# A change to a kernel

A Trainium2 kernel in raw Bass. Each change is traced through the code before it is run; then its result is given, and at the end why.

## The inputs

From the reference program:

~~~python
D_MODEL = 1024
BATCH = 1
SEQ = 256
DEPTH = 2
HEAD_DIM = 64
N_DIFF_HEADS = 4
DIFF_V_DIM = 2 * HEAD_DIM
DIFF_QK = N_DIFF_HEADS * 2 * HEAD_DIM
DIFF_WIDTH = N_DIFF_HEADS * DIFF_V_DIM
N_FOX_HEADS = 8
FOX_WIDTH = N_FOX_HEADS * HEAD_DIM
N_BUCKETS = 32
MAX_DISTANCE = 128
Q_BLOCK = 128
N_KEYS = 128
N_EXPERTS = N_KEYS * N_KEYS
PEER_HEADS = 8
PEER_TOPK = 16
PEER_QDIM = 256
PEER_HALF = PEER_QDIM // 2
TOKEN_BLOCK = 128
EPS = 1e-6
IN_SIZES = (DIFF_QK, DIFF_QK, DIFF_WIDTH, FOX_WIDTH, FOX_WIDTH, FOX_WIDTH, N_FOX_HEADS, D_MODEL, D_MODEL)
IN_WIDTH = sum(IN_SIZES)
CTX_LEN = 256
GRID_W = 64
N_MOD = 9
D_FF = 2816
FNET_GROUPS = 4
FNET_GROUP_DIM = 128
FNET_DIM = FNET_GROUPS * FNET_GROUP_DIM
NA_HEADS = 8
NA_HEAD_DIM = 64
NA_DIM = NA_HEADS * NA_HEAD_DIM
NA_KH = 8
NA_KW = 16
AB_IN_DIM = FNET_DIM + 3 * NA_DIM
AB_OUT_DIM = FNET_DIM + NA_DIM
MLA_HEADS = 8
MLA_NOPE = 128
MLA_ROPE = 64
MLA_V = 128
MLA_Q_RANK = 384
MLA_KV_RANK = 128
ROPE_BASE = 10000.0
def setup_inputs(seed=0):
    out = dict(first_inputs(seed))
    for name, value in second_inputs(seed + 1).items():
        if name != "x":
            out[name + "_2"] = value
    return out
def setup_inputs(seed=0):
    import zlib
    import numpy as np
    out = dict(_drawn_inputs(seed))
    spreads = {}
    factors = {'b_forget': 2.676,
     'diff_subln_g': 4.432,
     'norm2_g': 6.366,
     'final_norm_g': 2.815,
     'norm_g_2': 8.0,
     'ab_rpb_2': 8.0,
     'mla_g_q_2': 8.0,
     'mla_g_kv_2': 26.296,
     'final_g_2': 7.883}
    for name, (base, spread) in spreads.items():
        noise = np.random.default_rng([zlib.crc32(name.encode()), seed]).standard_normal(out[name].shape)
        drawn = base * np.exp(spread * noise) if base else spread * noise
        out[name] = __import__('jax').numpy.asarray(drawn.astype(out[name].dtype))
    for name, factor in factors.items():
        out[name] = (out[name] * factor).astype(out[name].dtype)
    return out
~~~

## The kernel

This version passes the check below. Parts that the changes do not touch are left out, as marked.

~~~python
import math
from contextlib import ExitStack
import numpy as np
import concourse.bass as bass
from concourse import mybir
F32 = mybir.dt.float32
F32R = mybir.dt.float32r
U32 = mybir.dt.uint32
ALU = mybir.AluOpType
ACT = mybir.ActivationFunctionType
AX = mybir.AxisListType.X
P = 128
D = 1024
KD = D // P
S = 256
NB = S // P
DEPTH = 2
EPS = 1e-6
HD = 64
# ... lines 20 to 25 left out
DFF = 2816
KF = DFF // P
# ... lines 28 to 30 left out
RING = 9
SPLIT = 4
GR = 12
# ... lines 34 to 39 stand in the diff
for _L in range(DEPTH):
    PLAN += [(f"{n}{_L}", f"{n}{_L}", c, False) for n, c in (
        ("dq", 4), ("dk", 4), ("vv", 8), ("fq", 4), ("fk", 4), ("gt", 16), ("mo", 8), ("ou", 8), ("wq", 16))]
    if _L == 0:
        PLAN += [("cup0", "up00", 44, False), ("cdn0", "dn00", 22, False), ("cabi", "abi", 12, False),
                 ("cabv", "abv", 4, False), ("cabo", "abo", 8, False)]
# ... lines 46 to 53 stand in the diff
JOBS_CTX = 16
JOBS_AB = 40
JOBS_MLA = 56
def lam_init(layer):
    return 0.8 - 0.6 * math.exp(-0.3 * layer)
def last_unit(m):
    return (KF * m + KF - 1) // 8
def spread(n, early):
    halves, first = 2 * (QUADS - 2 - PEQ), 2 * (QUADS // 2 - PEQ)
    cut = early * n * first / halves
    at = [int(cut * i / first if i < first else cut + (n - cut) * (i - first) / (halves - first)) for i in range(halves)] + [n]
# ... lines 65 to 83 left out
def program(nc, io, place):
    with ExitStack() as ctx:
        sem = lambda name: ctx.enter_context(nc.semaphore(name))
        def sb(stack, name, shape, dt=F32):
            return stack.enter_context(nc.sbuf_tensor(name, shape, dt))
        bank = [ctx.enter_context(nc.psum_tensor(f"bank{i}", [P, 512], F32)) for i in range(8)]
        first, raw_before, split_before, order = {}, {}, {}, []
        n_raw = n_split = 0
        for name, src, n, split in PLAN:
# ... lines 93 to 101 left out
        n_sq, n_tok, n_tr, n_eva, n_evd, t_ready = (sem(n) for n in (
            "norm_squares", "norm_scaled", "norm_transposed", "norm_evac_act", "norm_evac_dve", "t_ready"))
# ... lines 104 to 109 left out
        a_lg, a_mt, a_ex, a_rc, a_wt, a_tr, a_cp, a_pv, a_out = (sem(n) for n in (
            "att_logits", "att_max", "att_exp", "att_recip", "att_weights", "att_transposed", "att_copied",
            "att_values", "att_out"))
# ... lines 113 to 123 left out
        ab_ev, ab_v, ab_f1, ab_f1c, ab_f2, ab_y = (sem(n) for n in (
# ... lines 125 to 127 left out
        keep = {n: sb(ctx, n + "_sb", list(io[n].shape)) for n in (
            "ident", "half", "ada_b", "norm_g", "ones", "cdft", "tdft", "mla_gkv")}
        ident, half, ones = keep["ident"], keep["half"], keep["ones"]
        stat = sb(ctx, "stat", [P, 2, 16])
        pr = sb(ctx, "att_p", [P, 2, 512])
        pt = sb(ctx, "att_pt", [P, 2, 512])
        hT = sb(ctx, "hT", [P, KD, S])
        ctxK = sb(ctx, "ctxK", [P, 4, S])
        ctxV = sb(ctx, "ctxV", [P, NB, 512])
        ckr = sb(ctx, "ckr", [P, 2, 2 * S])
        gs = sb(ctx, "gs", [P, 4, S])
        rs = sb(ctx, "rs", [P, 4, S])
# ... lines 140 to 152 stand in the diff
        cand = sb(block1, "cand", [P, TOPK * TOPK])
        topv = sb(block1, "topv", [P, 2, TOPK])
        topi = sb(block1, "topi", [P, 2, TOPK], U32)
# ... lines 156 to 225 left out
        def att_plain_max(dve, J, g, nk, lb=0):
# ... lines 227 to 231 left out
        def att_exp(act, J, g, nk, biased, lb=0):
# ... lines 233 to 241 left out
        def att_weights(dve, J, g, nk, mix=None):
# ... lines 243 to 680 left out
        def act_two_heads(act, dst, bk):
            for m in range(2):
                last = act.activation(dst[:, m, :], bk, ACT.Copy, scale=half[:, m:m + 1])
            return last
# ... lines 685 to 763 left out
        def act_ab_evac(act, t, bk, u, q, kT):
            if t < 4:
                last = act.activation(u[:, t, :], bk, ACT.Copy)
            elif t < 8:
                last = act_two_heads(act, q[:, 2 * (t - 4):2 * (t - 4) + 2, :], bk)
            else:
                last = act.activation(kT[:, t - 8, :], bk, ACT.Copy)
            last.then_inc(ab_ev, 1)
# ... lines 772 to 829 left out
        def scalar(act):
            for L in range(DEPTH):
# ... lines 832 to 902 left out
                for Q in range(PEQ, QUADS):
                    for _ in range(turns[2 * (Q - PEQ)]):
                        next(steps, None)
# ... lines 906 to 911 stand in the diff
                    for _ in range(turns[2 * (Q - PEQ) + 1]):
                        next(steps, None)
                for _ in steps:
# ... lines 915 to 918 left out
        def act_scores(act, L, h):
# ... lines 920 to 922 left out
            for b in range(NB):
                act.wait_ge(sc_mm, 16 * L + 2 * h + b + 1)
                act.activation((sc0, sc1)[b][:, h, :, :], bank[6 + b][:, 0:S].rearrange("p (c n) -> p c n", c=2), ACT.Copy,
                               scale=ss[:, 1, b:b + 1]).then_inc(sc_ev, 1)
# ... lines 927 to 1188 left out
        def vector(dve):
            for L in range(DEPTH):
# ... lines 1191 to 1280 left out
                for Q in range(QUADS):
                    now = turns[2 * (Q - PEQ):2 * (Q - PEQ) + 2] if Q >= PEQ else (0, 0)
                    dve_gather(dve, L, Q, lambda: [next(steps, None) for _ in range(now[0])],
# ... lines 1284 to 1289 stand in the diff
                    raise AssertionError("steps of the context stream are left over")
                dve_sum(dve, L, QUADS - 1)
# ... lines 1292 to 1295 left out
        NORMS = ((0, 0), (0, 1), (0, 2), (1, 0), (1, 1), (1, 2))
# ... lines 1297 to 1299 left out
        def late_loads(pool):
            pool.wait_ge(n_eva, 10)
            pool.wait_ge(n_evd, 10)
            for name in ("mla_gq", "rope", "rotm", "final_g"):
                pool.dma_start(late[name][:], io[name]).then_inc(late_in, 16)
            pool.wait_ge(sp_used, S0[0] + 3 * KF)
            pool.dma_start(na_bias[:], io["na_bias"]).then_inc(bias_in, 16)
        def store(sp):
            for k in range(KD):
                sp.wait_ge(l_a, 8 * 6 + k + 1)
                sp.dma_start(io["out"][:, k, :], h2[:, k, :]).then_inc(stored, 16)
            sp.wait_ge(stored, 16 * KD)
        def pe_lat_stat(pe, n, k):
            pe.wait_ge(l_sq, 8 * n + k + 1)
            pe.matmul(bank[6][:, 0:S], ones[:, 0, :], sqb[:, k % 4, :], start=(k == 0), stop=(k == KD - 1)).then_inc(l_st, 1)
        def act_lat_square(act, n, k):
            if n:
                act.wait_ge(l_res, 8 * (n - 1) + k + 1)
# ... lines 1318 to 1348 stand in the diff
                dve.wait_ge(sp_used, S0[FFN_NORM.index(R)] + 44 + last_unit(m) + 1)
            else:
                dve.wait_ge(sp_used, split_before["abo" if R == 1 else "mwo"] + m + 1)
            dve.scalar_tensor_tensor(out=hT[:, m, :], in0=bank[4 + m % 2][:, 0:S],
                                     scalar=mods[:, L, (3 * j + 2) * KD + m, LAT:LAT + 1], in1=hT[:, m, :], op0=ALU.mult,
                                     op1=ALU.add).then_inc(l_res, 1)
        def act_high(act, s):
            u = split_units[s]
            act.wait_ge(slot_full[u % RING], 16 * (u // RING + 1))
            if s >= SPLIT:
                act.wait_ge(sp_used, s - SPLIT + 1)
            act.activation(wr[:, s % SPLIT, :], ring[:, u % RING, :], ACT.Copy).then_inc(w_high, 1)
        def dve_low(dve, s):
            u = split_units[s]
            dve.wait_ge(w_high, s + 1)
            dve.tensor_tensor(wl[:, s % SPLIT, :], ring[:, u % RING, :], wr[:, s % SPLIT, :], ALU.subtract).then_inc(w_low, 1)
        def pe_three(pe, out, s, i, ah, al, start, stop):
            cols = slice(i * P, (i + 1) * P)
# ... lines 1367 to 1400 stand in the diff
                    m, k = (8 * d + i) // KF, (8 * d + i) % KF
                    if k == 0 and m >= 2:
                        pe.wait_ge(l_res, 8 * n + m - 1)
                    if m == 0:
                        pe.wait_ge(l_fl, KF * F + k + 1)
                    last = pe_three(pe, bank[4 + m % 2][:, 0:S], s0 + 44 + d, i, fr[:, k, :], fl[:, k, :], k == 0, k == KF - 1)
                last.then_inc(sp_used, 1)
# ... lines 1408 to 1463 stand in the diff
            half_ = slice(hh % 2 * HD, (hh % 2 + 1) * HD)
            for kb in range(4):
                vals = lab_v if kb < NB else ctxV
                last = pe.matmul(bank[4 + J % 2][half_, 0:P], vals[:, kb % NB, hh * HD:(hh + 1) * HD],
# ... lines 1468 to 1489 stand in the diff
                    if n >= 2:
                        pe.wait_ge(a_ex, J - 1)
                    for m, keys in enumerate((lab_k, ctxK)):
# ... lines 1493 to 1512 left out
            pe.wait_ge(a_out, JOBS_AB + 16)
            for st in range(8):
                if st >= 2:
                    pe.wait_ge(l_res, 8 + st - 1)
                pe.wait_ge(w_low, LAB_O + st + 1)
# ... lines 1518 to 1539 stand in the diff
                    att_exp(act, JOBS_AB + n, 1, 2 * S, True)
                if 1 <= n <= 16:
                    att_copy(act, JOBS_AB + n - 1, 4, 6)
                if n >= 2:
# ... lines 1544 to 1564 stand in the diff
                if n < 16:
                    att_biased_max(dve, JOBS_AB + n, 1, 2 * S, na_bias[:, n, :])
                    att_weights(dve, JOBS_AB + n, 1, 2 * S)
                if n >= 2:
# ... lines 1569 to 1588 stand in the diff
            last.then_inc(m_st, 1)
            pe.wait_ge(m_sq, 4)
            pe.matmul(bank[6][:, 0:S], ones[:, 2, :], sqb[:, 3, :], start=True, stop=True).then_inc(m_st, 1)
            for t in range(8):
                pe.wait_ge(w_low, M_Q + t + 1)
                if t == 0:
                    pe.wait_ge(m_cl, 3)
                    pe.wait_ge(m_ev, 4)
                if t >= 4:
                    pe.wait_ge(m_q, t - 3)
# ... lines 1599 to 1603 left out
            at = 0
# ... lines 1605 to 1629 left out
            for n in range(16 + 2):
                if n < 16:
                    J, hh = JOBS_MLA + n, n % 8
                    b = n // 8
                    pe.wait_ge(a_ex, J - 1)
                    cols = slice(b * P, (b + 1) * P)
# ... lines 1636 to 1641 left out
                if 0 <= n - 2:
                    J, hh = JOBS_MLA + n - 2, (n - 2) % 8
                    pe.wait_ge(a_cp, J + 1)
                    pe.wait_ge(a_out, J - 1)
# ... lines 1646 to 1649 left out
            pe.wait_ge(a_out, JOBS_MLA + 16)
# ... lines 1651 to 1676 stand in the diff
                act.activation(qT[:, t, :], bank[t % 4][:, :], ACT.Copy, scale=SCALE).then_inc(m_q, 1)
            for i in range(16):
                if i % 8 == 7:
                    act.wait_ge(unit_done, used("mkv", i // 8))
                else:
                    act.wait_ge(m_mm, i + 1 - i // 8)
                dst = kt[:, i, :] if i < 8 else vt[:, (i - 8) // 2, i % 2 * 512:(i % 2 + 1) * 512]
                act.activation(dst, bank[i % 4][:, :], ACT.Copy).then_inc(m_kv, 1)
            for n in range(18):
# ... lines 1686 to 1688 left out
                    att_copy(act, JOBS_MLA + n - 1, 4, 2)
# ... lines 1690 to 1716 stand in the diff
            dve.wait_ge(m_rs, 2)
            dve.scalar_tensor_tensor(out=ckr[:, 0, 0:S], in0=ckr[:, 0, 0:S], scalar=keep["mla_gkv"][:, 0:1], in1=rs[:, 2, :],
                                     op0=ALU.mult, op1=ALU.mult).then_inc(m_ap, 1)
            for t in range(8):
                dve_low(dve, M_Q + t + SPLIT)
# ... lines 1722 to 1731 stand in the diff
                    if n < 2:
                        dve.wait_ge(a_tr, JOBS_MLA + n - 1)
                    att_weights(dve, JOBS_MLA + n, 1, 2 * S)
                if n >= 2:
# ... lines 1736 to 1749 stand in the diff
            pe_ffn(pe, 2)
            pe_mla(pe)
            pe_ffn(pe, 3)
# ... lines 1753 to 1758 stand in the diff
            act_lat_ab(act)
# ... lines 1760 to 1762 left out
            act_ffn(act, 3)
# ... lines 1764 to 1769 stand in the diff
            dve_ffn(dve, 2)
            dve_mla(dve)
# ... lines 1772 to 1778 stand in the diff
        mod_step = sem("mods_step")
        n_root, n_rstd, ds_root, c_root, l_root, m_root = (sem(n) for n in (
# ... lines 1781 to 1787 stand in the diff
            "mla_roped", "mla_kv_mm", "mla_kv"))
        stored = sem("stored")
        a_or, ab_yl, m_cr, m_cl = (sem(n) for n in ("att_out_high", "fft_low", "mla_cq_high", "mla_cq_low"))
        sqb = gs
# ... lines 1792 to 1820 stand in the diff
            sync(sp)
            store(sp)
# ... lines 1823 to 1826 left out
def _tiles(w):
    K, M = w.shape
    return w.reshape(K // P, P, M // P, P).transpose(2, 1, 0, 3).reshape(M // P, P, K)
# ... lines 1830 to 1844 left out
def _layout(v):
    f = np.float32
    parts = {}
    for L in range(DEPTH):
# ... lines 1849 to 1855 left out
        for j in range(2):
            gu = np.stack([_tiles(v["ffn_w_gate_2"][L, j]), _tiles(v["ffn_w_up_2"][L, j])], 1)
            parts[f"up{L}{j}"] = gu.reshape(2 * KF, P, UW)
# ... lines 1859 to 1864 stand in the diff
    uq = v["mla_w_uq_2"][0].reshape(384, 8, 192)
    wr = np.concatenate([uq[:, :, 128:], np.zeros((384, 8, HD), f)], 2)
    uq = np.concatenate([uq[:, :, :128].reshape(384, 1024), wr.reshape(384, 1024)], 1)
# ... lines 1868 to 1870 left out
    parts["mwo"] = _tiles(v["mla_w_o_2"][0])
    place, at = {}, 0
# ... lines 1873 to 1878 stand in the diff
    io["ident"] = np.eye(P, dtype=f)
# ... lines 1880 to 1896 left out
    for L in range(DEPTH):
# ... lines 1898 to 1927 left out
    io["rope"] = np.stack([np.tile(np.cos(ang).T, (2, 1)), np.tile(np.sin(ang).T, (2, 1))], 1).astype(f)
# ... lines 1929 to 1936 left out
def kernel(**inputs):
    import concourse.bacc as bacc
    from concourse.bass_utils import run_bass_kernel_spmd
    arrays, place = _layout({k: np.asarray(v) for k, v in inputs.items()})
    nc = bacc.Bacc("TRN2", target_bir_lowering=False, num_devices=1)
    io = {n: nc.dram_tensor("in_" + n, a.shape, F32, kind="ExternalInput").ap() for n, a in arrays.items()}
    io["out"] = nc.dram_tensor("out_0", (P, KD, S), F32, kind="ExternalOutput").ap()
# ... lines 1944 to 1947 left out
~~~

## The check

Each version is built for the chip and then run in the instruction-level simulator with its race detector on. The run must end, and the outputs must be finite and agree with the reference within bounds. A version can fail by a data race, a semaphore race, a deadlock, NaN or inf, wrong values, a read of memory that it has not written, or a refusal by the build. The simulator fills memory that was never written with NaN and refuses most reads of bytes that still belong to an earlier tile. The race detector takes semaphore waits and drains, with what follows from them, as order. Queue order serves between TensorE's matmuls and transposes, except in the row-tile case below; on another engine it does not order a compute instruction's write after an earlier compute instruction's read, whatever the distance. It also counts as data races, when nothing orders them, two engines on one PSUM bank and 32-partition quadrant, reads included; two matmuls from different row tiles of one tiling mode into one bank and quadrant; and two Pool instructions in which different Q7 cores both read or both write the same 16 partitions, the cores being counted from each operand's start partition. A wait on an engine's compute instruction covers its earlier compute instructions. Most reads of SBUF or PSUM bytes last written under another tensor's name are refused, padding included.

## Change 1, to the kernel above

~~~diff
--- before.py
+++ after.py
@@ -34,6 +34,7 @@
 QUADS = NB * SLOTS // 4
 PEQ = 5
 UPS = 46
+SX = S + 2
 TAIL = 30
 LAT, CTX = 0, 1
 PLAN = []
@@ -46,8 +47,8 @@
     else:
         PLAN += [("cup1", "up01", 44, False), ("cdn1", "dn01", 22, False), ("cup2", "up10", 44, False),
                  ("cdn2", "dn10", 22, False), ("ckv", "mkr", 2, False)]
-PLAN += [("up0", "up00", 44, True), ("dn0", "dn00", 22, True), ("abi", "abi", 12, True), ("abv", "abv", 4, True),
-         ("abo", "abo", 8, True), ("up1", "up01", 44, True), ("dn1", "dn01", 22, True), ("up2", "up10", 44, True),
+PLAN += [("up0", "up00", 44, True), ("dn0", "dn00", 22, True), ("abu", "abi", 8, True), ("abt", "abt", 4, True),
+         ("abk", "abk", 4, True), ("abo", "abo", 8, True), ("up1", "up01", 44, True), ("dn1", "dn01", 22, True), ("up2", "up10", 44, True),
          ("dn2", "dn10", 22, True), ("mcq", "mcq", 3, True), ("mkr", "mkr", 2, True), ("muq", "muq", 8, True),
          ("mkv", "mkv", 2, False), ("mwo", "mwo", 8, True), ("up3", "up11", 44, True), ("dn3", "dn11", 22, True)]
 JOBS1 = (0, 24)
@@ -140,13 +141,13 @@
         mods = sb(ctx, "mods", [P, DEPTH, NMOD * KD, 2])
         gA = sb(ctx, "gA", [P, DEPTH, 3, KD, 2])
         block1 = ExitStack()
+        qkT = sb(block1, "qkT", [P, 24, S])
+        xc = sb(block1, "xc", [P, KD, S])
         x = sb(block1, "x", [P, NB, D])
         one = {n: sb(block1, n + "_sb", list(io[n].shape)) for n in (
             "norm1_g", "norm2_g", "final_norm_g", "causal", "subln_g", "lam", "b_forget", "tri", "pick", "relb", "w_ff",
             "keysT", "iota16")}
-        xc = sb(block1, "xc", [P, KD, S])
         t_tok = sb(block1, "t_tok", [P, NB, D])
-        qkT = sb(block1, "qkT", [P, 24, S])
         gring = sb(block1, "gring", [P, GR, D])
         heads = sb(block1, "heads", [P, 2 * ND, S])
         dg = sb(block1, "dg", [P, 2, 4, P])
@@ -906,6 +907,9 @@
                     act_gather(act, L, Q)
                     if Q == QUADS - 2:
                         act_norm_squares(act, z + 2, [0])
+                    if L == DEPTH - 1 and Q >= QUADS - 2:
+                        for s in range(2):
+                            act_high(act, 2 * (Q - QUADS + 2) + s)
                     if Q == QUADS - 1:
                         act_norm_evac(act, z + 2, next_gain(L), [0])
                         act.activation(stat[:, 0, 12:13], half[:, 2:3], ACT.Sqrt)
@@ -1284,6 +1288,9 @@
                                lambda: [next(steps, None) for _ in range(now[1])])
                     if Q == QUADS - 2:
                         dve_norm_scale(dve, z + 2, [0])
+                    if L == DEPTH - 1 and Q >= QUADS - 2:
+                        for s in range(2):
+                            dve_low(dve, 2 * (Q - QUADS + 2) + s)
                     if Q == QUADS - 1:
                         dve_norm_evac(dve, z + 2, next_gain(L), [0])
                 for _ in steps:
@@ -1318,31 +1325,31 @@
             if k >= 4:
                 act.wait_ge(l_st, 8 * n + k - 3)
             act.activation(sqb[:, k % 4, :], hT[:, k, :], ACT.Square).then_inc(l_sq, 1)
+        def act_lat_high(act, n, k):
+            L, j = NORMS[n]
+            if k == 0:
+                act.activation(high[n][:, :, S:SX], mods[:, L, 3 * j * KD:(3 * j + 1) * KD, :], ACT.Copy).then_inc(l_sh, 1)
+            if n:
+                act.wait_ge(l_res, 8 * (n - 1) + k + 1)
+            act.activation(high[n][:, k, 0:S], hT[:, k, :], ACT.Copy, scale=gA[:, L, j, k, LAT:LAT + 1]).then_inc(l_h, 1)
+        def dve_lat_low(dve, n, k):
+            L, j = NORMS[n]
+            if k == 0:
+                dve.wait_ge(l_sh, n + 1)
+                dve.tensor_tensor(low[n][:, :, S:SX], mods[:, L, 3 * j * KD:(3 * j + 1) * KD, :], high[n][:, :, S:SX],
+                                  ALU.subtract).then_inc(l_shl, 1)
+            dve.wait_ge(l_h, 8 * n + k + 1)
+            if n:
+                dve.wait_ge(l_res, 8 * (n - 1) + k + 1)
+            dve.scalar_tensor_tensor(out=low[n][:, k, 0:S], in0=hT[:, k, :], scalar=gA[:, L, j, k, LAT:LAT + 1],
+                                     in1=high[n][:, k, 0:S], op0=ALU.mult, op1=ALU.subtract).then_inc(l_l, 1)
         def act_lat_root(act, n):
             act.wait_ge(l_st, 8 * n + 8)
             act.activation(rs[:, 3, :], bank[6][:, 0:S], ACT.Sqrt, bias=half[:, 2:3]).then_inc(l_root, 1)
-        def act_lat_h(act, n):
-            L, j = NORMS[n]
-            act_lat_root(act, n)
-            for k in range(KD):
-                act.wait_ge(l_a, 8 * n + k + 1)
-                act.activation(hr[:, k, :], qb[:, k, :], ACT.Identity, bias=mods[:, L, 3 * j * KD + k, LAT:LAT + 1]
-                               ).then_inc(l_h, 1)
         def dve_lat_rstd(dve, n):
             dve.wait_ge(l_root, n + 1)
-            dve.reciprocal(rs[:, 0, :], rs[:, 3, :]).then_inc(l_rs, 1)
+            dve.reciprocal(rsx[:, 0:S], rs[:, 3, :]).then_inc(l_rs, 1)
             dve.wait_ge(l_rs, n + 1)
-        def dve_lat_apply(dve, n):
-            L, j = NORMS[n]
-            for k in range(KD):
-                if n:
-                    dve.wait_ge(l_l, 8 * (n - 1) + k + 1)
-                dve.scalar_tensor_tensor(out=qb[:, k, :], in0=hT[:, k, :], scalar=gA[:, L, j, k, LAT:LAT + 1],
-                                         in1=rs[:, 0, :], op0=ALU.mult, op1=ALU.mult).then_inc(l_a, 1)
-            for k in range(KD):
-                dve.wait_ge(l_h, 8 * n + k + 1)
-                dve.scalar_tensor_tensor(out=hl[:, k, :], in0=qb[:, k, :], scalar=mods[:, L, 3 * j * KD + k, LAT:LAT + 1],
-                                         in1=hr[:, k, :], op0=ALU.add, op1=ALU.subtract).then_inc(l_l, 1)
         def dve_residual(dve, R, m):
             L, j = NORMS[R]
             if R in FFN_NORM:
@@ -1367,34 +1374,40 @@
             pe.matmul(out, wr[:, s % SPLIT, cols], ah, start=start, stop=False)
             pe.matmul(out, wr[:, s % SPLIT, cols], al, start=False, stop=False)
             return pe.matmul(out, wl[:, s % SPLIT, cols], ah, start=False, stop=stop)
-        def pe_units_three(pe, n, units):
-            for u, out, free, value in units:
+        def pe_first_units(pe, n, units):
+            pe.wait_ge(l_sh, n + 1)
+            for i, (u, out) in enumerate(units):
                 pe.wait_ge(w_low, u + 1)
-                if free is not None:
-                    pe.wait_ge(free, value)
                 for k in range(KD):
                     cols = slice(k * P, (k + 1) * P)
                     pe.wait_ge(l_h, 8 * n + k + 1)
-                    pe.matmul(out, wr[:, u % SPLIT, cols], hr[:, k, :], start=(k == 0), stop=False)
-                    pe.matmul(out, wl[:, u % SPLIT, cols], hr[:, k, :], start=False, stop=False)
-            for u, out, _, _ in units:
+                    pe.matmul(out, wr[:, u % SPLIT, cols], high[n][:, k, :], start=(k == 0), stop=False)
+                    pe.matmul(out, wl[:, u % SPLIT, cols], high[n][:, k, :], start=False, stop=False)
+                if n == 0 and i >= 2:
+                    for k in range(4 * (i - 2), 4 * (i - 1)):
+                        pe_lat_stat(pe, n, k)
+                if n and i == 1:
+                    pe_lat_stat(pe, n, 7)
+            pe.wait_ge(l_shl, n + 1)
+            for u, out in units:
                 for k in range(KD):
                     pe.wait_ge(l_l, 8 * n + k + 1)
-                    last = pe.matmul(out, wr[:, u % SPLIT, k * P:(k + 1) * P], hl[:, k, :], start=False, stop=(k == KD - 1))
+                    last = pe.matmul(out, wr[:, u % SPLIT, k * P:(k + 1) * P], low[n][:, k, :], start=False, stop=(k == KD - 1))
                 last.then_inc(sp_used, 1)
-        def pe_unit_three(pe, u, out, high, low):
+        def pe_normed_unit(pe, n, u, out):
+            pe_unit_three(pe, u, out, [high[n][:, k, :] for k in range(KD)], [low[n][:, k, :] for k in range(KD)])
+        def pe_unit_three(pe, u, out, a_high, a_low):
             pe.wait_ge(w_low, u + 1)
             for k in range(KD):
-                last = pe_three(pe, out, u, k, high[k], low[k], k == 0, k == KD - 1)
+                last = pe_three(pe, out, u, k, a_high[k], a_low[k], k == 0, k == KD - 1)
             last.then_inc(sp_used, 1)
         def pe_ffn(pe, F):
             n, s0 = FFN_NORM[F], S0[F]
-            pe_units_three(pe, n, [(s0 + t, bank[2 * (t % 2) + t // 2][:, 0:S], None, 0) for t in range(4)])
+            pe_first_units(pe, n, [(s0 + t, bank[2 * (t % 2) + t // 2][:, 0:SX]) for t in range(4)])
             for t in range(4, 44):
                 m = t // 2
-                pe.wait_ge(l_f if t % 2 else l_si, KF * F + m - 1)
-                pe_unit_three(pe, s0 + t, bank[2 * (t % 2) + m % 2][:, 0:S], [hr[:, k, :] for k in range(KD)],
-                              [hl[:, k, :] for k in range(KD)])
+                pe.wait_ge(l_tu if t % 2 else l_tg, KF * F + m - 1)
+                pe_normed_unit(pe, n, s0 + t, bank[2 * (t % 2) + m % 2][:, 0:SX])
             for d in range(22):
                 pe.wait_ge(w_low, s0 + 44 + d + 1)
                 for i in range(8):
@@ -1408,56 +1421,75 @@
                 for m in range(KD):
                     if last_unit(m) + 2 == d:
                         pe_lat_stat(pe, n + 1, m)
-            for m in range(KD):
-                if last_unit(m) + 2 > 21:
-                    pe_lat_stat(pe, n + 1, m)
+            if F == 3:
+                pe_lat_stat(pe, 6, 7)
         def act_ffn(act, F):
             n, s0 = FFN_NORM[F], S0[F]
-            if F == 0:
-                for s in range(SPLIT):
-                    act_high(act, s0 + s)
-            act_lat_h(act, n)
+            def f_high(m):
+                act.wait_ge(l_f, KF * F + m + 1)
+                act.activation(fr[:, m, :], ft[:, m % 2, :], ACT.Copy).then_inc(l_fr, 1)
+            act_lat_root(act, n)
             for m in range(KF):
-                act.wait_ge(sp_used, s0 + 2 * m + 1)
+                act_high(act, s0 + 2 * m + 4)
+                act.wait_ge(l_tg, KF * F + m + 1)
                 if m >= 2:
                     act.wait_ge(l_f, KF * F + m - 1)
-                act.activation(sg[:, m % 2, :], bank[m % 2][:, 0:S], ACT.Silu).then_inc(l_si, 1)
-                act_high(act, s0 + 2 * m + 4)
+                act.activation(sg[:, m % 2, :], tg[:, m % 2, 0:S], ACT.Silu, bias=tg[:, m % 2, S:S + 1]).then_inc(l_si, 1)
+                if m:
+                    f_high(m - 1)
                 act_high(act, s0 + 2 * m + 5)
-                act.wait_ge(l_f, KF * F + m + 1)
-                act.activation(fr[:, m, :], ft[:, m % 2, :], ACT.Copy).then_inc(l_fr, 1)
+            f_high(KF - 1)
             for d in range(23):
                 if d == 2:
                     act.activation(stat[:, 0, 12:13], half[:, 2:3], ACT.Sqrt)
+                for m in range(KD):
+                    if last_unit(m) + 1 == d:
+                        if F < 3:
+                            act_lat_high(act, n + 1, m)
+                        act_lat_square(act, n + 1, m)
                 if d < (18 if F == 3 else 22):
                     act_high(act, s0 + 48 + d)
-                for m in range(KD):
-                    if last_unit(m) + 1 == d:
-                        act_lat_square(act, n + 1, m)
         def dve_ffn(dve, F):
             n, s0 = FFN_NORM[F], S0[F]
-            if F == 0:
-                for s in range(SPLIT):
-                    dve_low(dve, s0 + s)
+            def f_product(m):
+                dve.wait_ge(l_si, KF * F + m + 1)
+                dve.wait_ge(l_tu, KF * F + m + 1)
+                if m >= 2:
+                    dve.wait_ge(l_fr, KF * F + m - 1)
+                    dve.wait_ge(l_fl, KF * F + m - 1)
+                dve.scalar_tensor_tensor(out=ft[:, m % 2, :], in0=tu[:, m % 2, 0:S], scalar=tu[:, m % 2, S:S + 1],
+                                         in1=sg[:, m % 2, :], op0=ALU.add, op1=ALU.mult).then_inc(l_f, 1)
+            def f_low(m):
+                dve.wait_ge(l_fr, KF * F + m + 1)
+                dve.tensor_tensor(fl[:, m, :], ft[:, m % 2, :], fr[:, m, :], ALU.subtract).then_inc(l_fl, 1)
             dve_lat_rstd(dve, n)
-            dve_lat_apply(dve, n)
             for m in range(KF):
+                dve.wait_ge(sp_used, s0 + 2 * m + 1)
+                if m >= 2:
+                    dve.wait_ge(l_si, KF * F + m - 1)
+                dve.tensor_tensor(tg[:, m % 2, :], bank[m % 2][:, 0:SX], rsx[:, :], ALU.mult).then_inc(l_tg, 1)
+                if m:
+                    f_product(m - 1)
                 dve_low(dve, s0 + 2 * m + 4)
-                dve.wait_ge(l_si, KF * F + m + 1)
+                if m:
+                    f_low(m - 1)
                 dve.wait_ge(sp_used, s0 + 2 * m + 2)
                 if m >= 2:
-                    dve.wait_ge(l_fr, KF * F + m - 1)
-                dve.tensor_tensor(ft[:, m % 2, :], sg[:, m % 2, :], bank[2 + m % 2][:, 0:S], ALU.mult).then_inc(l_f, 1)
+                    dve.wait_ge(l_f, KF * F + m - 1)
+                dve.tensor_tensor(tu[:, m % 2, :], bank[2 + m % 2][:, 0:SX], rsx[:, :], ALU.mult).then_inc(l_tu, 1)
                 dve_low(dve, s0 + 2 * m + 5)
-                dve.wait_ge(l_fr, KF * F + m + 1)
-                dve.tensor_tensor(fl[:, m, :], ft[:, m % 2, :], fr[:, m, :], ALU.subtract).then_inc(l_fl, 1)
+            f_product(KF - 1)
+            f_low(KF - 1)
             for d in range(23):
+                ready = [m for m in range(KD) if last_unit(m) + 1 == d]
+                for m in ready:
+                    dve_residual(dve, n, m)
                 if d < (18 if F == 3 else 22):
                     dve_low(dve, s0 + 48 + d)
-                for m in range(KD):
-                    if last_unit(m) + 1 == d:
-                        dve_residual(dve, n, m)
-        LAB_U, LAB_V, LAB_O = (split_before[n] for n in ("abi", "abv", "abo"))
+                if F < 3:
+                    for m in ready:
+                        dve_lat_low(dve, n + 1, m)
+        LAB_U, LAB_O = (split_before[n] for n in ("abu", "abo"))
         def pe_lat_values(pe, J, hh):
             pe.wait_ge(a_cp, J + 1)
             pe.wait_ge(a_out, J - 1)
@@ -1468,22 +1500,16 @@
                                  pt[:, J % 2, kb * P:(kb + 1) * P], start=(kb == 0), stop=(kb == 3))
             last.then_inc(a_pv, 1)
         def pe_lat_ab(pe):
-            pe_units_three(pe, 1, [(LAB_U + t, bank[t][:, 0:S], None, 0) for t in range(4)])
-            for t in range(4, 12):
-                pe.wait_ge(ab_ev, 12 + t - 3)
-                pe_unit_three(pe, LAB_U + t, bank[t % 4][:, 0:S], [hr[:, k, :] for k in range(KD)], [hl[:, k, :] for k in range(KD)])
-            for i in range(4):
-                pe.wait_ge(w_low, LAB_V + i + 1)
-                at = (LAB_V + i) % SPLIT
-                for kk in range(2):
-                    k, cols = 2 * i + kk, slice(kk * 512, (kk + 1) * 512)
-                    for b in range(NB):
-                        toks = slice(b * P, (b + 1) * P)
-                        pe.matmul(bank[4 + b][:, :], hr[:, k, toks], wr[:, at, cols], start=(k == 0), stop=False)
-                        pe.matmul(bank[4 + b][:, :], hr[:, k, toks], wl[:, at, cols], start=False, stop=False)
-                        last = pe.matmul(bank[4 + b][:, :], hl[:, k, toks], wr[:, at, cols], start=False, stop=(k == KD - 1))
-                last.then_inc(sp_used, 1)
-            pe.wait_ge(ab_ev, 24)
+            pe_first_units(pe, 1, [(LAB_U + t, bank[t][:, 0:SX]) for t in range(4)])
+            for t in range(4, 16):
+                pe.wait_ge(ab_t, t - 3)
+                pe_normed_unit(pe, 1, LAB_U + t, bank[t % 4][:, 0:SX])
+            pe.wait_ge(ab_ev, 12 + 12)
+            for b in range(NB):
+                for c in range(4):
+                    last = pe.transpose(bank[4 + b][:, c * P:(c + 1) * P], lab_vT[:, c, b * P:(b + 1) * P], ident[:])
+                last.then_inc(ab_vt, 1)
+            pe.wait_ge(ab_ev, 12 + 16)
             for n in range(16 + 2):
                 if n < 16:
                     J, b, hh = JOBS_AB + n, n // 8, n % 8
@@ -1518,22 +1544,29 @@
                 for i, k in enumerate((4, 5, 6, 7, 0, 1, 2, 3)):
                     if st == 0 and k < 4:
                         pe.wait_ge(ab_yl, k + 1)
-                    hi, lo = (yr[:, k, :], yl[:, k, :]) if k < 4 else (hr[:, k - 4, :], hl[:, k - 4, :])
+                    hi, lo = (yr[:, k, 0:S], yl[:, k, 0:S]) if k < 4 else (hr1[:, k - 4, 0:S], hl1[:, k - 4, 0:S])
                     last = pe_three(pe, bank[4 + st % 2][:, 0:S], LAB_O + st, k, hi, lo, i == 0, i == KD - 1)
                 last.then_inc(sp_used, 1)
                 if st >= 2:
                     pe_lat_stat(pe, 2, st - 2)
             pe_lat_stat(pe, 2, 6)
-            pe_lat_stat(pe, 2, 7)
         def act_lat_ab(act):
-            act_lat_h(act, 1)
-            for t in range(12):
-                act.wait_ge(sp_used, LAB_U + t + 1)
-                act_ab_evac(act, t, bank[t % 4][:, 0:S], lab_u, lab_q, lab_k)
+            act_lat_root(act, 1)
+            for t in range(16):
                 act_high(act, LAB_U + t + SPLIT)
-            for i in range(4):
-                act_high(act, LAB_V + i + SPLIT)
+                act.wait_ge(ab_t, t + 1)
+                src, shift = tg[:, t % 2, 0:S], tg[:, t % 2, S:S + 1]
+                if 4 <= t < 8:
+                    whole = pt[:, t % 2, 0:S]
+                    act.activation(whole, src, ACT.Identity, bias=shift).then_inc(ab_qt, 1)
+                    act.wait_ge(ab_qt, t - 3)
+                    last = act_two_heads(act, lab_q[:, 2 * (t - 4):2 * (t - 4) + 2, :], whole)
+                else:
+                    dst = lab_u[:, t, :] if t < 4 else lab_vT[:, t - 8, :] if t < 12 else lab_k[:, t - 12, :]
+                    last = act.activation(dst, src, ACT.Identity, bias=shift)
+                last.then_inc(ab_ev, 1)
             for b in range(NB):
+                act.wait_ge(ab_vt, b + 1)
                 act.activation(lab_v[:, b, :], bank[4 + b][:, :], ACT.Copy).then_inc(ab_v, 1)
             for n in range(18):
                 if n < 16:
@@ -1544,21 +1577,25 @@
                     J, hh, toks = JOBS_AB + n - 2, (n - 2) % 8, slice((n - 2) // 8 * P, ((n - 2) // 8 + 1) * P)
                     half_ = slice(hh % 2 * HD, (hh % 2 + 1) * HD)
                     act.wait_ge(a_pv, J + 1)
-                    act.activation(hr[half_, hh // 2, toks], bank[4 + J % 2][half_, 0:P], ACT.Copy).then_inc(a_or, 1)
+                    act.activation(hr1[half_, hh // 2, toks], bank[4 + J % 2][half_, 0:P], ACT.Copy).then_inc(a_or, 1)
             for g in range(6):
                 if g < 4:
                     act_fft_channels(act, 1, g)
                 if g >= 2:
                     act.wait_ge(ab_f2, 4 + g - 1)
-                    act.activation(yr[:, g - 2, :], bank[6 + g % 2][:, 0:S], ACT.Copy).then_inc(ab_y, 1)
+                    act.activation(yr[:, g - 2, 0:S], bank[6 + g % 2][:, 0:S], ACT.Copy).then_inc(ab_y, 1)
             act.activation(stat[:, 0, 12:13], half[:, 2:3], ACT.Sqrt)
             for st in range(8):
+                act_lat_high(act, 2, st)
+                act_lat_square(act, 2, st)
                 act_high(act, LAB_O + st + SPLIT)
-                act_lat_square(act, 2, st)
         def dve_lat_ab(dve):
             dve_lat_rstd(dve, 1)
-            dve_lat_apply(dve, 1)
             for t in range(16):
+                dve.wait_ge(sp_used, LAB_U + t + 1)
+                if t >= 2:
+                    dve.wait_ge(ab_ev, 12 + t - 1)
+                dve.tensor_tensor(tg[:, t % 2, :], bank[t % 4][:, 0:SX], rsx[:, :], ALU.mult).then_inc(ab_t, 1)
                 dve_low(dve, LAB_U + t + SPLIT)
             dve.wait_ge(bias_in, 16)
             for n in range(18):
@@ -1569,20 +1606,21 @@
                     J, hh, toks = JOBS_AB + n - 2, (n - 2) % 8, slice((n - 2) // 8 * P, ((n - 2) // 8 + 1) * P)
                     half_ = slice(hh % 2 * HD, (hh % 2 + 1) * HD)
                     dve.wait_ge(a_or, n - 1)
-                    dve.tensor_tensor(hl[half_, hh // 2, toks], bank[4 + J % 2][half_, 0:P], hr[half_, hh // 2, toks],
+                    dve.tensor_tensor(hl1[half_, hh // 2, toks], bank[4 + J % 2][half_, 0:P], hr1[half_, hh // 2, toks],
                                       ALU.subtract).then_inc(a_out, 1)
             for g in range(4):
                 dve.wait_ge(ab_y, 4 + g + 1)
-                dve.tensor_tensor(yl[:, g, :], bank[6 + g % 2][:, 0:S], yr[:, g, :], ALU.subtract).then_inc(ab_yl, 1)
+                dve.tensor_tensor(yl[:, g, 0:S], bank[6 + g % 2][:, 0:S], yr[:, g, 0:S], ALU.subtract).then_inc(ab_yl, 1)
             for st in range(8):
+                dve_residual(dve, 1, st)
                 dve_low(dve, LAB_O + st + SPLIT)
-                dve_residual(dve, 1, st)
+                dve_lat_low(dve, 2, st)
         SCALE = (P + HD) ** -0.5
         M_Z, M_Q, M_O = (split_before[n] for n in ("mcq", "muq", "mwo"))
         def pe_mla(pe):
             pe.wait_ge(late_in, 64)
-            pe_units_three(pe, 4, [(M_Z + t, bank[t][:, 0:S], None, 0) for t in range(4)])
-            pe_unit_three(pe, M_Z + 4, bank[4][:, 0:S], [hr[:, k, :] for k in range(KD)], [hl[:, k, :] for k in range(KD)])
+            pe_first_units(pe, 4, [(M_Z + t, bank[t][:, 0:SX]) for t in range(4)])
+            pe_normed_unit(pe, 4, M_Z + 4, bank[4][:, 0:SX])
             for k in range(3):
                 pe.wait_ge(m_sq, k + 1)
                 last = pe.matmul(bank[5][:, 0:S], ones[:, 1, :], sqb[:, k, :], start=(k == 0), stop=(k == 2))
@@ -1651,26 +1689,27 @@
             for st in range(8):
                 if st >= 2:
                     pe.wait_ge(l_res, 32 + st - 1)
-                pe_unit_three(pe, M_O + st, bank[4 + st % 2][:, 0:S], [hr[:, k, :] for k in range(KD)], [hl[:, k, :] for k in range(KD)])
+                pe_unit_three(pe, M_O + st, bank[4 + st % 2][:, 0:S], [hr1[:, k, 0:S] for k in range(KD)],
+                              [hl1[:, k, 0:S] for k in range(KD)])
                 if st >= 2:
                     pe_lat_stat(pe, 5, st - 2)
             pe_lat_stat(pe, 5, 6)
-            pe_lat_stat(pe, 5, 7)
         def act_mla(act):
-            act_lat_h(act, 4)
+            act_lat_root(act, 4)
             for t in range(5):
-                act.wait_ge(sp_used, M_Z + t + 1)
-                dst = qb[:, t, :] if t < 3 else ckr[:, t - 3, 0:S]
-                act.activation(dst, bank[t][:, 0:S], ACT.Copy).then_inc(m_ev, 1)
+                act_high(act, M_Z + t + SPLIT)
+                act.wait_ge(m_t, t + 1)
+                dst = cq[:, t, :] if t < 3 else ckr[:, t - 3, 0:S]
+                last = act.activation(dst, tg[:, t % 2, 0:S], ACT.Identity, bias=tg[:, t % 2, S:S + 1])
                 if t < 4:
-                    act.activation(sqb[:, t, :], bank[t][:, 0:S], ACT.Square).then_inc(m_sq, 1)
-                act_high(act, M_Z + t + SPLIT)
+                    last = act.activation(sqb[:, t, :], tg[:, t % 2, 0:S], ACT.Square, bias=tg[:, t % 2, S:S + 1])
+                last.then_inc(m_ev, 1)
             for i in range(2):
                 act.wait_ge(m_st, i + 1)
                 act.activation(rs[:, 1 + i, :], bank[5 + i][:, 0:S], ACT.Sqrt, bias=half[:, 2:3]).then_inc(m_root, 1)
             for k in range(3):
                 act.wait_ge(m_ap, k + 1)
-                act.activation(cqr[:, k, :], qb[:, k, :], ACT.Copy).then_inc(m_cr, 1)
+                act.activation(cqr[:, k, :], cq[:, k, :], ACT.Copy).then_inc(m_cr, 1)
             for t in range(8):
                 act.wait_ge(sp_used, M_Q + t + 1)
                 act_high(act, M_Q + t + SPLIT)
@@ -1690,27 +1729,38 @@
                 if n >= 2:
                     J, hh, toks = JOBS_MLA + n - 2, (n - 2) % 8, slice((n - 2) // 8 * P, ((n - 2) // 8 + 1) * P)
                     act.wait_ge(a_pv, J + 1)
-                    act.activation(hr[:, hh, toks], bank[4 + J % 2][:, 0:P], ACT.Copy).then_inc(a_or, 1)
+                    act.activation(hr1[:, hh, toks], bank[4 + J % 2][:, 0:P], ACT.Copy).then_inc(a_or, 1)
             act.activation(stat[:, 0, 12:13], half[:, 2:3], ACT.Sqrt)
             for st in range(8):
+                act_lat_high(act, 5, st)
+                act_lat_square(act, 5, st)
                 act_high(act, M_O + st + SPLIT)
-                act_lat_square(act, 5, st)
         def dve_mla(dve):
+            def product(t):
+                dve.wait_ge(sp_used, M_Z + t + 1)
+                if t >= 2:
+                    dve.wait_ge(m_ev, t - 1)
+                dve.tensor_tensor(tg[:, t % 2, :], bank[t][:, 0:SX], rsx[:, :], ALU.mult).then_inc(m_t, 1)
             dve_lat_rstd(dve, 4)
-            dve_lat_apply(dve, 4)
+            product(0)
+            product(1)
             dve_low(dve, M_Z + SPLIT)
+            product(2)
+            product(3)
+            dve_low(dve, M_Z + 1 + SPLIT)
+            product(4)
             dve.wait_ge(late_in, 64)
             dve.wait_ge(m_root, 1)
             dve.reciprocal(rs[:, 1, :], rs[:, 1, :]).then_inc(m_rs, 1)
             dve.wait_ge(m_ev, 4)
             dve.wait_ge(m_rs, 1)
             for k in range(3):
-                dve.scalar_tensor_tensor(out=qb[:, k, :], in0=qb[:, k, :], scalar=late["mla_gq"][:, k:k + 1], in1=rs[:, 1, :],
+                dve.scalar_tensor_tensor(out=cq[:, k, :], in0=cq[:, k, :], scalar=late["mla_gq"][:, k:k + 1], in1=rs[:, 1, :],
                                          op0=ALU.mult, op1=ALU.mult).then_inc(m_ap, 1)
             for k in range(3):
                 dve.wait_ge(m_cr, k + 1)
-                dve.tensor_tensor(cql[:, k, :], qb[:, k, :], cqr[:, k, :], ALU.subtract).then_inc(m_cl, 1)
-            for t in range(4):
+                dve.tensor_tensor(cql[:, k, :], cq[:, k, :], cqr[:, k, :], ALU.subtract).then_inc(m_cl, 1)
+            for t in range(1, 4):
                 dve_low(dve, M_Z + 1 + t + SPLIT)
             dve.wait_ge(m_root, 2)
             dve.reciprocal(rs[:, 2, :], rs[:, 2, :]).then_inc(m_rs, 1)
@@ -1722,10 +1772,10 @@
             for i in range(9):
                 tile = ckr[:, 1, 0:S] if i == 0 else qT[:, 4 + (i - 1) // 2, (i - 1) % 2 * S:((i - 1) % 2 + 1) * S]
                 dve.wait_ge(m_rot, i + 1)
-                dve.tensor_tensor(ft[:, i % 2, :], bank[4 + i % 2][:, 0:S], late["rope"][:, 1, :], ALU.mult).then_inc(m_r1, 1)
+                dve.tensor_tensor(turned[:, i % 2, :], bank[4 + i % 2][:, 0:S], late["rope"][:, 1, :], ALU.mult).then_inc(m_r1, 1)
                 dve.tensor_tensor(tile, tile, late["rope"][:, 0, :], ALU.mult).then_inc(m_r1, 1)
                 dve.wait_ge(m_r1, 2 * i + 2)
-                dve.tensor_tensor(tile, tile, ft[:, i % 2, :], ALU.add).then_inc(m_rp, 1)
+                dve.tensor_tensor(tile, tile, turned[:, i % 2, :], ALU.add).then_inc(m_rp, 1)
             for n in range(18):
                 if n < 16:
                     att_plain_max(dve, JOBS_MLA + n, 1, 2 * S)
@@ -1736,14 +1786,12 @@
                     J = JOBS_MLA + n - 2
                     hh, toks = (n - 2) % 8, slice((n - 2) // 8 * P, ((n - 2) // 8 + 1) * P)
                     dve.wait_ge(a_or, 16 + n - 1)
-                    dve.tensor_tensor(hl[:, hh, toks], bank[4 + J % 2][:, 0:P], hr[:, hh, toks], ALU.subtract).then_inc(a_out, 1)
+                    dve.tensor_tensor(hl1[:, hh, toks], bank[4 + J % 2][:, 0:P], hr1[:, hh, toks], ALU.subtract).then_inc(a_out, 1)
             for st in range(8):
+                dve_residual(dve, 4, st)
                 dve_low(dve, M_O + st + SPLIT)
-                dve_residual(dve, 4, st)
+                dve_lat_low(dve, 5, st)
         def pe_second(pe):
-            pe.wait_ge(n_eva, 10)
-            for k in range(KD):
-                pe_lat_stat(pe, 0, k)
             pe_ffn(pe, 0)
             pe_lat_ab(pe)
             pe_ffn(pe, 1)
@@ -1753,6 +1801,9 @@
         def act_second(act):
             act.wait_ge(n_evd, 10)
             act.wait_ge(n_eva, 10)
+            act.activation(rsx[:, S:SX], keep["cdft"][:, 0:1].to_broadcast([P, 2]), ACT.Copy)
+            for k in range(KD):
+                act_lat_high(act, 0, k)
             for k in range(KD):
                 act_lat_square(act, 0, k)
             act_ffn(act, 0)
@@ -1764,6 +1815,8 @@
             act_lat_root(act, 6)
         def dve_second(dve):
             dve.wait_ge(n_eva, 10)
+            for k in range(KD):
+                dve_lat_low(dve, 0, k)
             dve_ffn(dve, 0)
             dve_lat_ab(dve)
             dve_ffn(dve, 1)
@@ -1772,7 +1825,7 @@
             dve_ffn(dve, 3)
             dve_lat_rstd(dve, 6)
             for k in range(KD):
-                dve.scalar_tensor_tensor(out=h2[:, k, :], in0=hT[:, k, :], scalar=late["final_g"][:, k:k + 1], in1=rs[:, 0, :],
+                dve.scalar_tensor_tensor(out=h2[:, k, :], in0=hT[:, k, :], scalar=late["final_g"][:, k:k + 1], in1=rsx[:, 0:S],
                                          op0=ALU.mult, op1=ALU.mult).then_inc(l_a, 1)
         CTX_STEPS, EARLY = (5 + UPS + TAIL + AB_STEPS, 5 + 2 * (UPS + TAIL) + 5), (1.0, 0.9)
         dve_at = [0]
@@ -1781,7 +1834,10 @@
             "norm_root", "norm_rstd", "subln_root", "ctx_root", "lat_root", "mla_root"))
         sp_used, w_high, w_low = sem("split_unit_done"), sem("weights_high"), sem("weights_low")
         l_sq, l_st, l_rs, l_a, l_h, l_l, l_res = (sem(n) for n in (
-            "lat_squares", "lat_stat", "lat_rstd", "lat_applied", "lat_h", "lat_h_low", "lat_residual"))
+            "lat_squares", "lat_stat", "lat_rstd", "lat_out", "lat_high", "lat_low", "lat_residual"))
+        l_sh, l_shl, l_tg, l_tu, ab_t, ab_qt, ab_vt, m_t = (sem(n) for n in (
+            "shift_high", "shift_low", "lat_gate_scaled", "lat_up_scaled", "ab_scaled", "ab_q_shifted", "ab_v_transposed",
+            "mla_scaled"))
         l_si, l_f, l_fr, l_fl = (sem(n) for n in ("lat_silu", "lat_f", "lat_f_high", "lat_f_low"))
         m_ev, m_sq, m_st, m_rs, m_ap, m_q, m_rot, m_r1, m_rp, m_mm, m_kv = (sem(n) for n in (
             "mla_evac", "mla_squares", "mla_stat", "mla_rstd", "mla_applied", "mla_q", "mla_rotated", "mla_rope_parts",
@@ -1792,29 +1848,37 @@
         block1.close()
         wr = sb(ctx, "wr", [P, SPLIT, UW], F32R)
         wl = sb(ctx, "wl", [P, SPLIT, UW], F32R)
-        ft = sb(ctx, "ft", [P, 2, S])
-        sg = sb(ctx, "sg", [P, 2, S])
-        qb = sb(ctx, "qb", [P, KD, S])
+        hr0 = sb(ctx, "hr0", [P, KD, SX], F32R)
+        hl0 = sb(ctx, "hl0", [P, KD, SX], F32R)
+        hr1 = sb(ctx, "hr1", [P, KD, SX], F32R)
+        hl1 = sb(ctx, "hl1", [P, KD, SX], F32R)
+        tg = sb(ctx, "tg", [P, 2, SX])
+        rsx = sb(ctx, "rsx", [P, SX])
         late = {n: sb(ctx, n + "_sb", list(io[n].shape)) for n in ("mla_gq", "rope", "rotm", "final_g")}
-        hr = sb(ctx, "hr", [P, KD, S], F32R)
-        hl = sb(ctx, "hl", [P, KD, S], F32R)
+        high, low = ([(a, b)[n in (1, 4)] for n in range(6)] for a, b in ((hr0, hr1), (hl0, hl1)))
         with ExitStack() as for_ffn:
             fr = sb(for_ffn, "fr", [P, KF, S], F32R)
             fl = sb(for_ffn, "fl", [P, KF, S], F32R)
+            tu = sb(for_ffn, "tu", [P, 2, SX])
+            sg = sb(for_ffn, "sg", [P, 2, S])
+            ft = sb(for_ffn, "ft", [P, 2, S])
         with ExitStack() as for_ab:
             na_bias = sb(for_ab, "na_bias_sb", list(io["na_bias"].shape))
             lab = sb(for_ab, "lab", [P, 20, S])
-            yr = sb(for_ab, "yr", [P, 4, S], F32R)
-            yl = sb(for_ab, "yl", [P, 4, S], F32R)
         with ExitStack() as for_mla:
             qT = sb(for_mla, "qT", [P, 8, 2 * S])
             kt = sb(for_mla, "kt", [P, NH, 2 * S])
             vt = sb(for_mla, "vt", [P, 4, D])
             cqr = sb(for_mla, "cqr", [P, 3, S], F32R)
             cql = sb(for_mla, "cql", [P, 3, S], F32R)
+            turned = sb(for_mla, "turned", [P, 2, S])
+        with ExitStack() as for_end:
+            h2 = sb(for_end, "h2", [P, KD, S])
         lab_u, lab_q, lab_k = lab[:, 0:4, :], lab[:, 4:12, :], lab[:, 12:16, :]
         lab_v = lab[:, 16:20, :].rearrange("p (b c) t -> p b (c t)", b=NB)
-        h2 = qb
+        lab_vT = pr[:, :, :].rearrange("p a (b t) -> p (a b) t", t=S)
+        yr, yl = hr1[:, 4:8, :], hl1[:, 4:8, :]
+        cq = qT[:, 6:8, :].rearrange("p a (b t) -> p (a b) t", t=S)
         block = ctx.enter_context(nc.Block())
         @block.sync
         def _(sp):
@@ -1859,6 +1923,7 @@
             parts[f"dn{L}{j}"] = _down(v["ffn_w_down_2"][L, j])
     ab = v["ab_w_in_2"][0]
     parts["abi"], parts["abv"], parts["abo"] = _tiles(ab[:, 0:1536]), _rows(ab[:, 1536:], 2), _tiles(v["ab_w_out_2"][0])
+    parts["abt"] = _tiles(ab[:, 1536:])
     wi = v["mla_w_in_2"][0]
     parts["mcq"] = _tiles(wi[:, 0:384])
     parts["mkr"] = _tiles(np.concatenate([wi[:, 384:], wi[:, 512:]], 1))
@@ -1873,6 +1938,7 @@
     for name, a in parts.items():
         place[name] = at
         at += a.shape[0]
+    place["abk"] = place["abi"] + 8
     io = {"stream": np.concatenate(list(parts.values()), 0)}
     io["x"] = v["x"][0].reshape(NB, P, D).transpose(1, 0, 2)
     io["half"] = np.concatenate([np.kron(np.eye(2), np.full((HD, 1), HD ** -0.5)), np.full((P, 1), EPS)], 1).astype(f)
~~~

### Trace

1. The diff, hunk by hunk.
 - SX = 258; the plan splits `abi`/`abv` into `abu` (8), `abt` (4), `abk` (4).
 - `qkT` and `xc` become the first tensors of `block1`.
 - `act_high`/`dve_low` for s = 0..3 move into the last two quads of layer 1.
 - `act_lat_high`/`dve_lat_low` replace `act_lat_h`/`dve_lat_apply`; `rsx` replaces `rs[:, 0]`.
 - `pe_first_units`/`pe_normed_unit` work on 258 columns, with new placing of the statistic matmuls.
 - `act_ffn`/`dve_ffn` use `tg`, `tu`, `l_tg`, `l_tu`.
 - The AB phase uses `ab_t`, `ab_qt`, `ab_vt`, `lab_vT` in `pr`, and `yr`/`yl` in `hr1`/`hl1`.
 - The MLA phase uses `m_t`, `cq` inside `qT`, `turned`, `hr1`/`hl1`; the increments after the evacuations change.
 - Entry and end: `act_second`, `dve_second`, `pe_second`, `h2` in its own tensor, new semaphores, allocations, `abt`/`abk` placement.

2. Early weights. For Q = QUADS-2, s is 0 and 1; for QUADS-1 it is 2 and 3. No `sp_used` wait applies since s < SPLIT, and `dve_low` waits `w_high >= s + 1`. Could `wr`/`wl` land on live bytes? UW is not printed; if it is 1024, each takes 16 KiB, over `qkT` (24 KiB) and `xc` (8 KiB). The context turns are spread over 2*(QUADS-2-PEQ) halves, so they appear to end before QUADS-2. The waits that order PE's last `qkT` reads are in lines left out.

3. Entry to the second program. The removed `pe.wait_ge(n_eva, 10)` guarded banks. Now PE waits `l_sh >= 1`, whose increment ACT gives only after `n_evd >= 10` and `n_eva >= 10`. That closes it. The `hT` bytes that DVE itself wrote are read in `dve_lat_low` after `l_h`, which follows the same `n_evd` wait.

4. `rsx[:, S:SX]` is written by ACT from `cdft[:, 0:1]`, before any `l_h` increment; DVE waits `l_h` before its products, so the write is ordered. Whether that column holds 1 rests on a line left out.

5. FFN banks. Gate m uses bank m%2, up m uses bank 2 + m%2. For m = 2, PE waits `l_tg >= KF*F + 1` (product 0 done) and `l_tu` likewise; for m = 21 the value is KF*F + 20, product 19. Both free the right bank. `tg` is rewritten at m after `l_si >= KF*F + m - 1`, meaning Silu of m-2 done. Good.

6. Statistics. last_unit is 2, 5, 8, 10, 13, 16, 19, 21, so stats 0 to 6 fall at d = 4..21 and stat 7 has no d below 22. It runs in the next `pe_first_units` at i = 1, or at the end when F = 3. ACT's square 7 sits at d = 22 after `l_res >= 8n + 8`, which DVE gives at its own d = 22 from `sp_used`. For n = 0, squares 4..7 wait `l_st >= 1..4`, given by the four stats after i = 2; stats 4..7 come after i = 3. No cycle here.

7. `high`: n = 2 and n = 3 both take `hr0`. The shift columns for n = 3 are written at d = 3 without an `l_res` wait. At d = 2 ACT already waited in `act_high(s0 + 50)` for `sp_used >= s0 + 47`, past all up matmuls of n = 2. Closed.

8. AB phase. 16 units, banks t%4; PE at t waits `ab_t >= t - 3`. `ab_ev` starts at 12 from the context: t = 15 brings it to 28, and PE waits 24 and then 28. `hr1` rows are overwritten by attention only after `a_pv`, past all unit matmuls. `lab_vT` is 4 x 256 inside `pr`, transposed before the attention of this phase. Closed.

9. MLA evacuations. The new ACT loop is `last = act.activation(dst, ...)`, then for t < 4 `last = act.activation(sqb[:, t, :], ..., ACT.Square, ...)`, then `last.then_inc(m_ev, 1)`. The earlier line ended in `.then_inc(m_sq, 1)`, and it is gone. Who now increments `m_sq`? No added line does. Yet `pe_mla` keeps, as context in its hunk, `pe.wait_ge(m_sq, k + 1)` for k = 0..2, and below it `pe.wait_ge(m_sq, 4)` stands outside every changed line. The old increments were exactly four (t = 0..3), which matches the wait value of 4, so no hidden increment is needed to account for the old count. `m_sq` stays at 0.

10. Following it: PE finishes unit M_Z + 4, then stops at `m_sq >= 1`. `m_st` does not rise, so ACT stops at `m_st >= 1` before its Sqrt. DVE stops at `m_root >= 1`. Nothing else releases PE, on any schedule.

11. The end. `store` has `sp.wait_ge(l_a, 8 * 6 + k + 1)`, that is 49 to 56, and no hunk touches it. The old total was six `dve_lat_apply` calls of 8, which is 48, plus 8 from the `h2` loop. `dve_lat_apply` is deleted, so `l_a` can reach only 8. The sync queue would wait for 49 for ever, even if step 10 were absent. Two stale counts therefore stand.

12. Remaining places. `cq` lies in `qT[:, 6:8]`; `qT` tile 6 is written after `sp_used` of M_Q units that waited `m_cl >= 3`, so the `cq` reads are over. `h2` covers the start of the FFN region, and its first write follows `l_root` of norm 6, past the down matmuls. `turned` replaces `ft` in the rotation and is written before it is read.

13. Weighing. No race found in the printed lines precedes the MLA phase; the `qkT` overlay and the `cdft` column remain uncertain. The unmet wait on `m_sq` is certain on every schedule and comes first, and the unmet `l_a` wait is a second certain one. The forecast is that the run stops with PE, ACT and DVE waiting.

Verdict before the run: it deadlocks (chance of passing: 2 in 100).

### Result

The version deadlocked.

~~~text
DeadlockException: Deadlock detected!
simulate(): machine quiescent with 27 timeline(s) still parked — deadlock:
  Core 0: PE is stuck at I-13371 (Matmult, kernel.py:1626): mla_squares (Se
~~~

## Trying a fix

Step 9 found this: the message's PE, stuck on `mla_squares`, waits on `m_sq`, which stays at 0. The repair counts `m_ev` instead, since for t < 4 it now fires on the Square. Step 11's stale `l_a` count in `store` becomes k + 1, for eight increments.

~~~diff
--- before.py
+++ after.py
@@ -1314,5 +1314,5 @@
         def store(sp):
             for k in range(KD):
-                sp.wait_ge(l_a, 8 * 6 + k + 1)
+                sp.wait_ge(l_a, k + 1)
                 sp.dma_start(io["out"][:, k, :], h2[:, k, :]).then_inc(stored, 16)
             sp.wait_ge(stored, 16 * KD)
@@ -1623,8 +1623,8 @@
             pe_normed_unit(pe, 4, M_Z + 4, bank[4][:, 0:SX])
             for k in range(3):
-                pe.wait_ge(m_sq, k + 1)
+                pe.wait_ge(m_ev, k + 1)
                 last = pe.matmul(bank[5][:, 0:S], ones[:, 1, :], sqb[:, k, :], start=(k == 0), stop=(k == 2))
             last.then_inc(m_st, 1)
-            pe.wait_ge(m_sq, 4)
+            pe.wait_ge(m_ev, 4)
             pe.matmul(bank[6][:, 0:S], ones[:, 2, :], sqb[:, 3, :], start=True, stop=True).then_inc(m_st, 1)
             for t in range(8):
~~~

`m_ev` reaches 4 on the fourth Square, so each statistic matmul follows its `sqb` write and no cycle arises: ACT needs only `m_t` before these increments. The output loop gives `l_a` the values 1 to 8, which `store` now awaits. The risk is a fault hidden behind the stop, in the MLA phase, the last FFN or the `h2` overlay, or a race reported only at the end; the printed waits there recount well. Chance of passing: 80 in 100.

The patched version passed the check.

The pass confirms that the two stale counts were what kept the version from finishing; the patched version was not run on a chip. The patch cures both. It adds no order, because `m_ev` sits on the Square that the deleted increment marked, and it gives up no overlap. No run tested the `l_a` edit alone. `m_sq` is still declared and could go. The forecast's "ACT needs only `m_t`" is false: `act_high` also waits for `slot_full` and `sp_used`.

## Why change 1 failed

The rule comes from the code: a wait for at least a count needs increments that reach it. Before the change, four squares, t = 0 to 3, met the waits of 1 to 4, and six norms of 8 increments plus the 8 of the `h2` loop met the waits of `store`.

A chip would hang too: the Trainium skill's page "Debugging Trainium Hangs" names an unsatisfiable set of semaphore waits as a cause.

The trace in hindsight. The verdict was right. Step 9 decided it, by pairing the deleted `m_sq` increment with the waits that remained, and step 10 followed the stop through ACT and DVE.

Step 11's second fault is real in the code, and the patched version has it repaired; the stop in MLA came earlier, so no run shows it alone.

The doubts left open in steps 2 and 4, the last `qkT` reads under `wr`/`wl` and the value of the `cdft` column, rested on left-out lines. The patched version touches neither and passes, which settles them as far as the check goes.

To carry over. When a change moves, merges or deletes an instruction that carries a semaphore increment, list every wait on that semaphore, including those in unchanged functions, and recount whether the increments left can reach each value.
